# A change to a kernel

A Trainium2 kernel in Tile for eight cores. Each change is traced through the code before it is run; then its result is given, and at the end why.

## The inputs

From the reference program:

~~~python
D_MODEL = 1024
BATCH = 1
SEQ = 1024
DEPTH = 1
CHUNK = 64
Q_BLOCK = 128
EPS = 1e-6
DA_HEADS = 4
DA_HEAD_DIM = 64
DA_V_DIM = 2 * DA_HEAD_DIM
DA_QK = DA_HEADS * 2 * DA_HEAD_DIM
DA_WIDTH = DA_HEADS * DA_V_DIM
GDN_HEADS = 4
GDN_K_DIM = 128
GDN_V_DIM = 128
GDN_QK = GDN_HEADS * GDN_K_DIM
GDN_WIDTH = GDN_HEADS * GDN_V_DIM
CONV_WIDTH = 4
N_BRANCHES = 2
D_IN = 2 * DA_QK + 2 * DA_WIDTH + 2 * GDN_QK + 2 * GDN_WIDTH + 2 * GDN_HEADS + N_BRANCHES * D_MODEL
kernel_name = "hybrid_diffattn_gdn_gated_merge"
_drawn_inputs = setup_float32
def setup_float32(seed: int = 0) -> dict:
    key = jax.random.key(0)
    ks = jax.random.split(key, 16)
    f32 = jnp.float32
    x = jax.random.normal(ks[0], (BATCH, SEQ, D_MODEL), f32)
    norm_w = 1.0 + 0.02 * jax.random.normal(ks[1], (DEPTH, D_MODEL), f32)
    w_in = jax.random.normal(ks[2], (DEPTH, D_MODEL, D_IN), f32) * D_MODEL ** -0.5
    da_q_gain = 1.0 + 0.02 * jax.random.normal(ks[3], (DEPTH, DA_HEAD_DIM), f32)
    da_k_gain = 1.0 + 0.02 * jax.random.normal(ks[4], (DEPTH, DA_HEAD_DIM), f32)
    da_lambda = 0.1 * jax.random.normal(ks[5], (DEPTH, 4, DA_HEAD_DIM), f32)
    da_out_gain = 1.0 + 0.02 * jax.random.normal(ks[6], (DEPTH, DA_V_DIM), f32)
    gdn_conv_w = jax.random.normal(ks[7], (DEPTH, CONV_WIDTH, 2 * GDN_QK + GDN_WIDTH), f32) * CONV_WIDTH ** -0.5
    gdn_a_log = jnp.log(jax.random.uniform(ks[8], (DEPTH, GDN_HEADS), f32, 1.0, 16.0))
    dt = jnp.exp(jax.random.uniform(ks[9], (DEPTH, GDN_HEADS), f32, math.log(1e-3), math.log(1e-1)))
    gdn_dt_bias = dt + jnp.log(-jnp.expm1(-dt))
    gdn_norm_w = 1.0 + 0.02 * jax.random.normal(ks[10], (DEPTH, GDN_V_DIM), f32)
    w_up_da = jax.random.normal(ks[11], (DEPTH, DA_WIDTH, D_MODEL), f32) * DA_WIDTH ** -0.5
    w_up_gdn = jax.random.normal(ks[12], (DEPTH, GDN_WIDTH, D_MODEL), f32) * GDN_WIDTH ** -0.5
    w_out = jax.random.normal(ks[13], (DEPTH, D_MODEL, D_MODEL), f32) * D_MODEL ** -0.5
    return {"x": x, "norm_w": norm_w, "w_in": w_in, "da_q_gain": da_q_gain,
            "da_k_gain": da_k_gain, "da_lambda": da_lambda, "da_out_gain": da_out_gain,
            "gdn_conv_w": gdn_conv_w, "gdn_a_log": gdn_a_log, "gdn_dt_bias": gdn_dt_bias,
            "gdn_norm_w": gdn_norm_w, "w_up_da": w_up_da, "w_up_gdn": w_up_gdn, "w_out": w_out}
def setup_float32(seed=0):
    import zlib
    import numpy as np
    out = dict(_drawn_inputs(seed))
    spreads = {}
    factors = {'norm_w': 3.653,
     'da_q_gain': 8.0,
     'da_k_gain': 8.0,
     'da_lambda': 3.821,
     'da_out_gain': 8.0,
     'gdn_norm_w': 8.0}
    for name, (base, spread) in spreads.items():
        noise = np.random.default_rng([zlib.crc32(name.encode()), seed]).standard_normal(out[name].shape)
        drawn = base * np.exp(spread * noise) if base else spread * noise
        out[name] = __import__('jax').numpy.asarray(drawn.astype(out[name].dtype))
    for name, factor in factors.items():
        out[name] = (out[name] * factor).astype(out[name].dtype)
    return out
def setup_inputs():
    return {k: jnp.asarray(v).astype(jnp.bfloat16) for k, v in setup_float32(0).items()}
~~~

## The kernel

This version passes the check below. Parts that the changes do not touch are left out, as marked.

~~~python
import concourse.bass as bass
import concourse.tile as tile
from concourse import mybir
from concourse.masks import make_identity
from concourse.kernels.custom_comms.mesh import (
    tile_mesh_allgather_device,
    tile_mesh_alltoall_device,
)
BF = mybir.dt.bfloat16
F32 = mybir.dt.float32
F32R = mybir.dt.float32r
ACT = mybir.ActivationFunctionType
ALU = mybir.AluOpType
AX = mybir.AxisListType
# ... lines 15 to 25 left out
def row_stats(c):
    nc = c.nc
    for hf in range(2):
# ... lines 29 to 34 left out
        nc.vector.tensor_scalar(c.var[:, h], c.ssq[:, h], 1.0 / 1024, EPS, ALU.mult, ALU.add)
        rsqrt(c, c.r[:, h], c.var[:, h], 4)
def load_wo(c):
    c.nc.sync.dma_start(c.x[:], c.ins["w_out"][0].rearrange("(k p) d -> p k d", p=128))
def own_rows(c):
    nc = c.nc
    nc.scalar.activation(c.junk[:], c.xo[:], ACT.Square, accum_out=c.sso[:])
    nc.vector.tensor_scalar(c.varo[:], c.sso[:], 1.0 / 1024, EPS, ALU.mult, ALU.add)
    rsqrt(c, c.ro[:], c.varo[:], 1)
    nc.vector.tensor_scalar(c.xon[:], c.xo[:], c.ro[:], None, ALU.mult)
def param_columns(c, ps, tag):
    nc = c.nc
    pr = ps.tile([128, 32], BF, name="prt", tag=tag)
    nc.tensor.transpose(pr[:, 0 : c.NR], c.rows[0 : c.NR, :], c.idb[0 : c.NR, 0 : c.NR])
    nc.vector.tensor_copy(c.cols[:, 0 : c.NR], pr[:, 0 : c.NR])
def x_transposed(c, t, xT, ps, tag):
    nc = c.nc
    p = ps.tile([128, 8, 128], BF, name=f"xtp{t}", tag=tag)
    for k in range(8):
        nc.tensor.transpose(p[:, k, :], c.x[:, t, k * 128 : (k + 1) * 128], c.idb[:])
    dst = xT[:, :, t * 128 : (t + 1) * 128]
    if t % 2 == 0:
        nc.vector.tensor_copy(dst, p[:])
    else:
        nc.scalar.copy(dst, p[:])
def gates_in(c, ps, tag):
    nc = c.nc
    p = ps.tile([128, 8, 128], BF, name="xotp", tag=tag)
    for k in range(8):
        nc.tensor.transpose(p[:, k, :], c.xon[:, k * 128 : (k + 1) * 128], c.idb[:])
    mult(nc.vector, c.xoT[:], p[:], c.cols[:, 0:8].unsqueeze(2).broadcast_to([128, 8, 128]))
def gate_pair(c, ps, tag, g):
    nc = c.nc
    p = ps.tile([128, 2, 128], F32, name=f"gp{g}", tag=tag)
    for q in range(2):
        ct = g * 2 + q
        for k in range(8):
            nc.tensor.matmul(
                p[:, q, :], c.wg[:, k, ct * 128 : (ct + 1) * 128], c.xoT[:, k, :],
                start=(k == 0), stop=(k == 7),
            )
    nc.scalar.activation(c.tg[:, g * 2 : (g + 1) * 2, :], p[:], ACT.Tanh, scale=0.5)
def st(*chains, ev=None):
    return chains, ev
class Lanes:
    def __init__(self, start):
        self.free = dict.fromkeys("PAVG", start)
        self.events, self.lanes = {}, []
    def add(self, gen, at=0.0):
        self.lanes.append([gen, at, None])
    def run(self):
        while self.lanes:
            best = None
            for lane in self.lanes:
                if lane[2] is not None:
                    if lane[2] not in self.events:
                        continue
                    lane[1], lane[2] = max(lane[1], self.events[lane[2]]), None
                if lane[1] <= self.free["P"]:
                    best = lane
                    break
                if best is None or lane[1] < best[1]:
                    best = lane
            assert best is not None, [lane[2] for lane in self.lanes]
            try:
                got = next(best[0])
            except StopIteration:
                self.lanes.remove(best)
                continue
            if isinstance(got, str):
                best[2] = got
                continue
            end = best[1]
            for chain in got[0]:
                t = best[1]
                for op in chain.split():
                    t = max(t, self.free[op[0]]) + float(op[1:])
                    self.free[op[0]] = t
                    t += 0.12
                end = max(end, t)
            best[1] = end
            if got[1]:
                self.events[got[1]] = end
def da_arm(c):
    tc, nc = c.tc, c.nc
    V, S, G, T = nc.vector, nc.scalar, nc.gpsimd, nc.tensor
    with tc.sbuf_pool(name="da", bufs=1) as sb, tc.sbuf_pool(name="daw", bufs=2) as wk, \
            tc.psum_pool(name="dap", bufs=2) as ps, tc.psum_pool(name="das", bufs=2) as pss, \
            tc.manual_schedule():
        wh = sb.tile([128, 8, 512], F32R, name="wh")
        lt = sb.tile([128, 2, 64], F32, name="lt")
        nl = sb.tile([128, 2], F32, name="nl")
        nlam = sb.tile([128, 1], F32, name="nlam")
        gq = sb.tile([128, 1], F32, name="gq")
        ev = sb.tile([128, 8], F32, name="ev")
        rh = sb.tile([128, 8], F32, name="rh")
        xT = sb.tile([128, 8, 1024], F32R, name="xTr")
        vt = sb.tile([128, 8, 128], BF, name="vt")
        zg = sb.tile([128, 8, 128], BF, name="zg")
        QT = [sb.tile([128, 1024], F32R, name=f"QT{j}") for j in range(2)]
        KT = sb.tile([128, 1024], F32R, name="KT")
        def xtr(t):
            p = ps.tile([128, 8, 128], BF, name=f"xtp{t}", tag="A")
# ... lines 138 to 146 stand in the diff
        def stats_end(u):
            h = slice(u * 2, u * 2 + 2)
            V.tensor_scalar(c.var[:, h], c.ssq[:, h], 1.0 / 1024, EPS, ALU.mult, ALU.add)
            rsqrt(c, c.r[:, h], c.var[:, h], 2)
# ... lines 151 to 174 stand in the diff
        qns = {}
        def qnorm(t):
            qn = wk.tile([128, 4, 64], F32, name="qn")
            mult(V, qn[:], pjs[t][:], rnn[t][:].unsqueeze(2).broadcast_to([128, 4, 64]))
            qns[t] = qn
        def qk_t(t):
            pt = ps.tile([128, 2, 128], F32, name=f"qt{t}", tag="A")
            for a in range(2):
                T.transpose(pt[:, a, :], qns[t][:, 2 * a : 2 * a + 2].rearrange("p a b -> p (a b)"), c.idf[:])
            sl = slice(t * 128, (t + 1) * 128)
            S.activation(QT[0][0:64, sl], pt[0:64, 0, :], ACT.Copy, scale=gq[0:64, :])
            V.tensor_copy(KT[:, sl], pt[:, 1, :])
            V.tensor_scalar(QT[1][64:128, sl], pt[64:128, 0, :], gq[64:128, :], None, ALU.mult)
        Pt, sumt = {}, {}
        def scores(i):
            n = (i + 1) * 128
            sums = wk.tile([128, 2], F32, name="sums")
            ss, Ps = [], []
            for j in range(2):
                s = pss.tile([128, 1024], F32, name=f"s{i}{j}", tag="S")
                for c0 in range(0, n, 512):
                    w = min(512, n - c0)
                    last = c0 + w == n
                    T.matmul(s[:, c0 : c0 + w], QT[j][:, i * 128 : (i + 1) * 128], KT[:, c0 : c0 + w], start=True, stop=not last)
                    if last:
                        T.matmul(s[:, n - 64 : n], c.idb[:], c.negm[:], start=False, stop=True)
                nm = wk.tile([128, 1], F32, name=f"nm{j}")
                V.tensor_reduce(nm[:], s[:, 0:n], AX.X, ALU.max, negate=True)
                P = wk.tile([128, 1024], BF, name=f"P{j}")
                S.activation(P[:, 0:n], s[:, 0:n], ACT.Exp, bias=nm[:], accum_out=sums[:, j : j + 1])
                Ps.append(P)
            Pt[i], sumt[i] = Ps, sums
        Ds = {}
        def weights(i):
            rs = wk.tile([128, 2], F32, name="rs")
            V.reciprocal(rs[:], sumt[i][:])
            mult(V, rs[:, 1:2], rs[:, 1:2], nlam[:])
            D = []
            for j in range(2):
                d = wk.tile([128, 128], BF, name=f"D{j}")
                V.tensor_scalar(d[:], c.idb[:], rs[:, j : j + 1], None, ALU.mult)
                D.append(d)
            Ds[i] = D
        PTs, os, ons = {}, {}, {}
        def p_t(i):
            PT = wk.tile([128, 8, 128], BF, name="PT")
            for g in range(0, i + 1, 4):
                m = min(4, i + 1 - g)
                p = ps.tile([128, 4, 128], F32, name=f"pt{i}{g}", tag="A")
                for b in range(m):
                    ks = slice((g + b) * 128, (g + b + 1) * 128)
                    T.matmul(p[:, b, :], Pt[i][0][:, ks], Ds[i][0][:], start=True, stop=False)
                    T.matmul(p[:, b, :], Pt[i][1][:, ks], Ds[i][1][:], start=False, stop=True)
                (V.tensor_copy if g == 0 else S.copy)(PT[:, g : g + m, :], p[:, 0:m, :])
            PTs[i] = PT
        def pv(i):
            p = ps.tile([128, 128], F32, name=f"o{i}", tag="B")
            for b in range(i + 1):
                T.matmul(p[:], PTs[i][:, b, :], vt[:, b, :], start=(b == 0), stop=(b == i))
            osq = wk.tile([128, 128], BF, name="osq")
            on = wk.tile([128, 1], F32, name="on")
            o = wk.tile([128, 128], F32, name="oc")
            V.tensor_copy(o[:], p[:])
            S.activation(osq[:], p[:], ACT.Square, accum_out=on[:])
            G.tensor_scalar(on[:], on[:], 1.0 / 128, EPS, ALU.mult, ALU.add)
            rsqrt(c, on[:], on[:], 1)
            os[i], ons[i] = o, on
        ys = {}
        def gated(i):
            y = wk.tile([128, 128], BF, name="y")
            V.scalar_tensor_tensor(y[:], os[i][:], ons[i][:], zg[:, i], ALU.mult, ALU.mult)
            ys[i] = y
        def y_t(i):
            yt = ps.tile([128, 128], BF, name=f"yt{i}", tag="B")
            T.transpose(yt[:], ys[i][:], c.idb[:])
            V.tensor_copy(c.ysend[:, i, :], yt[:])
        G.memset(QT[0][64:128, :].bitcast(F32), 0.0)
        G.memset(QT[1][0:64, :].bitcast(F32), 0.0)
        def fold(j):
            for k in range(8):
                src = c.w[:, k, j : j + 2].rearrange("p a b -> p (a b)")
                dst = wh[:, k, j * 128 : (j + 2) * 128]
                if k % 2:
# ... lines 258 to 332 stand in the diff
    with tc.sbuf_pool(name="gd", bufs=1) as sb, tc.sbuf_pool(name="gdw", bufs=2) as wk, \
            tc.psum_pool(name="gdp", bufs=4) as ps, tc.psum_pool(name="gdb", bufs=2) as psb, \
            tc.psum_pool(name="gdc", bufs=1) as psc, tc.psum_pool(name="gdo", bufs=1) as pso, \
            tc.manual_schedule():
        xT = sb.tile([128, 8, 1024], BF, name="xTb")
        rbc = sb.tile([128, 1024], F32, name="rbc")
        rr = sb.tile([128, 8], F32R, name="rr")
        idr = sb.tile([128, 128], F32R, name="idr")
        ab = sb.tile([128, 8, 2], F32, name="ab")
        zr = sb.tile([128, 8, 128], BF, name="zr")
        zg = sb.tile([128, 8, 128], BF, name="zg2")
        adf = sb.tile([128, 2], F32, name="adf")
# ... lines 345 to 347 left out
        be = sb.tile([128, 8], F32, name="be")
        be2 = sb.tile([128, 8], F32, name="be2")
        g = sb.tile([128, 8], F32, name="g")
        egd = sb.tile([128, 1], F32, name="egd")
# ... lines 352 to 356 left out
        raw = sb.tile([128, 3, 1028], BF, name="raw")
# ... lines 358 to 375 left out
        slot = dict(Xd="a", XdT="b", X2="c", X2T="d", P2="e", X4="f", X4T="g", P4="a", X8T="b", T16="c", R16="d", Y16="f", T32="g", R32="a", Y32="e", T64="c", R64="d", Y64="b", R128="g", P1="h", nwT="h")
# ... lines 377 to 384 left out
        def tri(t, cmp, keep, fill, pattern, cm):
            G.memset(t[:], keep)
            G.affine_select(out=t[:], in_=t[:], compare_op=cmp, fill=fill, base=0, pattern=pattern, channel_multiplier=cm)
        def diags(j):
            for q in range(4 * j, 4 * j + 4):
                G.tensor_scalar(diag[:, q], c.idb[:], c.cols[:, 8 + q : 9 + q], None, ALU.mult)
        def block_mask(b):
            m = bd[b]
            G.memset(m[:], 1.0)
            v3 = m[:].rearrange("p (n b) -> p n b", b=b)
            G.affine_select(out=v3, in_=v3, compare_op=ALU.is_ge, fill=0.0, base=0, pattern=[[-b, 128 // b], [0, b]], channel_multiplier=1)
            G.affine_select(out=v3, in_=v3, compare_op=ALU.is_gt, fill=0.0, base=b, pattern=[[b, 128 // b], [0, b]], channel_multiplier=-1)
        def rstat(hf):
            h = slice(hf * 4, hf * 4 + 4)
            V.tensor_scalar(c.var[:, h], c.ssq[:, h], 1.0 / 1024, EPS, ALU.mult, ALU.add)
            rsqrt(c, c.r[:, h], c.var[:, h], 4)
        def rspread(hf):
            h = slice(hf * 4, hf * 4 + 4)
            V.tensor_copy(rr[:, h], c.r[:, h])
            p = ps.tile([128, 4, 128], F32, name=f"rb{hf}", tag="A")
            for q in range(4):
                t = hf * 4 + q
                T.matmul(p[:, q], rr[:, t : t + 1].broadcast_to([128, 128]), idr[:], start=True, stop=True)
# ... lines 408 to 417 stand in the diff
        tri(nmu, ALU.is_ge, 0.0, NEG, [[0, 1], [1, 128]], -1)
        G.memset(onesf[:], 1.0)
        G.memset(onesb[:], 1.0)
        G.memset(raw[:, :, 0:4], 0.0)
        pab = pso.tile([128, 8, 2], F32, name="pab", tag="O")
        def abproj(t):
            for k in range(8):
                T.matmul(pab[:, t], xT[:, k, t * 128 : (t + 1) * 128], c.wab[:, k], start=(k == 0), stop=(k == 7))
        for t in range(8):
            p = ps.tile([128, 8, 128], BF, name=f"xtp{t}", tag="A")
            for k in range(8):
                T.transpose(p[:, k, :], c.x[:, t, k * 128 : (k + 1) * 128], c.idb[:])
            V.tensor_copy(xT[:, :, t * 128 : (t + 1) * 128], p[:])
            if t == 0:
                param_columns(c, ps, "A")
                V.tensor_copy(idr[:], c.idf[:])
                diags(1)
            if t == 1:
                V.tensor_copy(Ur[:], U[:])
                mult(V, c.wab[:], c.wab[:], c.cols[:, 0:8].unsqueeze(2).broadcast_to([128, 8, 2]))
# ... lines 438 to 444 stand in the diff
            if t == 4:
                rstat(0)
        rstat(1)
        block_mask(16)
        wscale(1)
        abproj(6)
        abproj(7)
        load_wo(c)
        L8 = Lanes(16.0)
# ... lines 454 to 459 stand in the diff
            na = sb.tile([128, 8], F32, name="na")
            V.scalar_tensor_tensor(na[:], a[:], -1.0, a[:], ALU.mult, ALU.min)
            S.activation(be[:], ab[:, :, 1], ACT.Tanh, scale=0.5)
# ... lines 463 to 480 stand in the diff
            S.activation(eg[:], p[:], ACT.Exp)
            mult(V, beg[:], be[:], eg[:, 0])
            yield st("P.3 A.1 V.1", ev="eg")
            for hf in range(2):
                h4 = slice(hf * 4, hf * 4 + 4)
                hs = slice(hf * 512, (hf + 1) * 512)
                p = ps.tile([128, 4, 128], F32, name=f"gl{hf}", tag="A")
                T.matmul(p[:], Ur[:], gl[:, h4], start=True, stop=False)
                T.matmul(p[:], c.idb[:], nml[:].broadcast_to([128, 4, 128]), start=False, stop=True)
                S.activation(gml[:, h4], p[:], ACT.Exp)
                yield st("P.55 A.48", ev=f"gml{hf}")
            for hf in range(2):
# ... lines 493 to 495 left out
                p = ps.tile([128, 4, 128], F32, name=f"eb{hf}", tag="A")
                for q, t, sl in tiles(hf):
                    T.matmul(p[:, q], gr[:, t : t + 1].broadcast_to([128, 128]), Ur[:], start=True, stop=True)
                S.activation(egb[:, hs], p[:].rearrange("p a b -> p (a b)"), ACT.Exp)
                yield st("P.3 A.48", ev=f"egb{hf}")
                p = ps.tile([128, 4, 128], F32, name=f"gu{hf}", tag="A")
                T.matmul(p[:], c.idb[:], nmu[:].broadcast_to([128, 4, 128]), start=True, stop=False)
                for q in range(4):
                    T.matmul(p[:, q], gl[:, hf * 4 + q], Ur[:], start=False, stop=(q == 3))
                S.activation(gmu[:, h4], p[:], ACT.Exp)
                yield st("P.6 A.48", ev=f"gmu{hf}")
        k2s, q2s = {}, {}
        def lane_qkv(work):
            for j, hf in work:
                yield f"r{hf}"
                hs = slice(hf * 512, (hf + 1) * 512)
# ... lines 512 to 524 stand in the diff
                th = wk.tile([128, 512], BF, name="cth")
                S.activation(th[:], p[:], ACT.Tanh, scale=0.5)
                V.scalar_tensor_tensor((qT, kT, vT)[j][:, hs], th[:], 1.0, p[:], ALU.add, ALU.mult)
                if j == 1:
                    k2s[hf] = wk.tile([128, 512], BF, name="k2")
                    S.activation(k2s[hf][:], kT[:, hs], ACT.Square)
                if j == 0:
                    q2s[hf] = wk.tile([128, 512], BF, name="q2")
                    G.tensor_tensor(q2s[hf][:], qT[:, hs], qT[:, hs], ALU.mult)
                yield st("P1.05 A.48 V.6" + (" A.52" if j == 1 else ""), ev=f"{'qkv'[j]}{hf}")
        XT, Xm, Rm, Nw = {}, {}, {}, {}
        def lane_inverse(hf):
# ... lines 537 to 539 left out
            p = ps.tile([128, 4], F32, name=f"ssk{hf}", tag="A")
            for q, t, sl in tiles(hf):
                T.matmul(p[:, q : q + 1], k2s[hf][:, q * 128 : (q + 1) * 128], onesb[:], start=True, stop=True)
            V.tensor_scalar(ssp[:, h4], p[:], 4 * EPS, None, ALU.add)
# ... lines 544 to 547 left out
            G.tensor_tensor(vbs[:, h4], vbs[:, h4], be2[:, h4], ALU.mult)
            if hf == 0:
                block_mask(32)
                block_mask(64)
                G.tensor_tensor(lev[16][:], bd[32][:], bd[16][:], ALU.subtract)
                G.tensor_tensor(lev[32][:], bd[64][:], bd[32][:], ALU.subtract)
                G.tensor_scalar(lev[64][:], bd[64][:], -1.0, 1.0, ALU.mult, ALU.add)
            X, XT, Xd, XdT, P1 = mat("X"), mat("XT"), mat("Xd"), mat("XdT"), mat("P1")
            p = ps.tile([128, 4, 128], F32, name=f"KK{hf}", tag="A")
            for q, t, sl in tiles(hf):
                T.matmul(p[:, q], kT[:, sl], kT[:, sl], start=True, stop=True)
            for q, t, sl in tiles(hf):
                V.scalar_tensor_tensor(X[:, q], p[:, q], nbs[:, t : t + 1], gml[:, t], ALU.mult, ALU.mult)
            mult(V, Xd[:], X[:], bc4(bd[16]))
            yield st("P.3 V.3 V1.05 V.34", ev=f"kbs{hf}")
            p = ps.tile([128, 4, 128], BF, name=f"xt{hf}", tag="A")
            for q in range(4):
                T.transpose(p[:, q], X[:, q], c.idb[:])
            mult(V, XdT[:], p[:], bc4(bd[16]))
            S.copy(XT[:], p[:])
            V.tensor_tensor(P1[:], Xd[:], bc4(c.idb), ALU.add)
            Z = {}
            for b in (16, 32, 64):
                Z[b] = mat(f"Z{b}")
                G.tensor_tensor(Z[b][:], (XT if b < 64 else X)[:], bc4(lev[b]), ALU.mult)
            yield st("P.27 V.34 V.34", "A.48")
            def step(name, l, r, add=None, eng=None):
                p = ps.tile([128, 4, 128], F32, name=f"{name}{hf}", tag="A")
# ... lines 576 to 578 left out
                if add is not None:
                    V.tensor_tensor(o[:], p[:], add, ALU.add)
                elif eng is V:
                    V.tensor_copy(o[:], p[:])
                else:
                    S.copy(o[:], p[:])
# ... lines 585 to 587 left out
            yield st("P.27 A.48", "P.27 V.6")
            P2 = step("P2", X2T, P1, P1[:])
            X4 = step("X4", X2T, X2)
            X4T = step("X4T", X2, X2T)
            yield st("P.27 V.6", "P.27 A.48", "P.27 A.48")
            P4 = step("P4", X4T, P2, P2[:])
            X8T = step("X8T", X4, X4T, bc4(c.idb))
            yield st("P.27 V.6", "P.27 V.6")
            Tm = step("T16", X8T, P4)
            R = step("R16", P4, X8T, eng=V)
            yield st("P.27 A.48", "P.27 V.6")
            for b in (16, 32):
                Y = step(f"Y{b}", Z[b], Tm)
                yield st("P.27 A.48")
# ... lines 602 to 604 left out
                yield st("P.27 V.6", "P.27 V.6")
            Y = step("Y64", Z[64], R)
            yield st("P.27 A.48")
            R = step("R128", Tm, Y, R[:])
            Rm[hf] = R
            yield st("P.27 V.6")
            yield f"ops{hf}"
            nwT = mat("nwT")
            p = ps.tile([128, 4, 128], F32, name=f"wT{hf}", tag="A")
            for q in range(4):
                T.matmul(p[:, q], Ops[hf][0][:, q], R[:, q], start=True, stop=True)
            S.activation(nwT[:], p[:], ACT.Copy, scale=-1.0)
            Nw[hf] = nwT
            yield st("P.27 A.48", ev=f"inv{hf}")
        Ops = {}
        def lane_operands(hf):
# ... lines 621 to 625 left out
            p = ps.tile([128, 4, 128], BF, name=f"kt{hf}", tag="A")
# ... lines 627 to 629 left out
            for q, t, sl in tiles(hf):
                S.activation(kt[:, q], p[:, q], ACT.Copy, scale=eg[:, 1, t : t + 1])
            yield st("P.27 V.6", "A1.0")
# ... lines 633 to 635 left out
            p = ps.tile([128, 4, 128], F32, name=f"QK{hf}", tag="A")
# ... lines 637 to 640 left out
            yield st("P.27 V.6 V.34")
            yield f"v{hf}"
            p = ps.tile([128, 4, 128], BF, name=f"vt{hf}", tag="A")
            for q, t, sl in tiles(hf):
                T.transpose(p[:, q], vT[:, sl], c.idb[:])
            for q, t, sl in tiles(hf):
                S.activation(vb[:, q], p[:, q], ACT.Copy, scale=vbs[:, t : t + 1])
            p = ps.tile([128, 4], F32, name=f"ssq{hf}", tag="A")
            for q in range(4):
                T.matmul(p[:, q : q + 1], q2s[hf][:, q * 128 : (q + 1) * 128], onesb[:], start=True, stop=True)
            V.tensor_scalar(oe[:, h4], p[:], 4 * EPS, 128 * EPS, ALU.add, ALU.mult)
            yield st("P.27 A1.0", "P.1 V.1", ev=f"ops{hf}")
# ... lines 653 to 658 left out
        def lane_chain():
            st_ = None
            for hf in range(2):
# ... lines 662 to 664 left out
                po = pso.tile([128, 4, 128], F32, name=f"o{hf}", tag="O")
                for q, t, sl in tiles(hf):
                    pv = ring_slot()
                    T.matmul(pv, R[:, q], vb[:, q], start=True, stop=(t == 0))
                    if t:
                        T.matmul(pv, nwT[:, q], st_[:], start=False, stop=True)
                    vn = wk.tile([128, 128], BF, name="vn")
                    V.tensor_copy(vn[:], pv)
                    yield st("P.14 V.2")
                    if t < 7:
                        pst = ring_slot()
                        T.matmul(pst, kt[:, q], vn[:], start=True, stop=True)
                        nst = wk.tile([128, 128], BF, name="st")
                        if t:
                            V.scalar_tensor_tensor(nst[:], st_[:], eg[:, 2, t : t + 1], pst, ALU.mult, ALU.add)
                        else:
                            V.tensor_copy(nst[:], pst)
                    if t:
                        T.matmul(po[:, q], qd[:, sl], st_[:], start=True, stop=False)
                    T.matmul(po[:, q], AT[:, q], vn[:], start=(t == 0), stop=True)
                    if q == 0:
                        oc[hf] = wk.tile([128, 4, 128], F32, name="oc")
                    S.copy(oc[hf][:, q], po[:, q])
                    st_ = nst
                    yield st("P.21 V.26", "A.2", ev=f"o{t}")
        def lane_out(t):
            hf, q = t // 4, t % 4
# ... lines 692 to 698 stand in the diff
            rsqrt(c, on[:], on[:], 1)
            yield st("A.26 G.15 G.51")
            y = wk.tile([128, 128], BF, name="yo")
            V.scalar_tensor_tensor(y[:], o, on[:], zg[:, t], ALU.mult, ALU.mult)
            p = psb.tile([128, 128], BF, name=f"yt{t}", tag="B")
            T.transpose(p[:], y[:], c.idb[:])
            S.copy(c.ysend[:, t], p[:])
# ... lines 706 to 714 stand in the diff
                    t0 = hf * 4 + e * 2
                    p = psb.tile([128, 2, 128], F32, name=f"zp{hf}{e}", tag="B")
                    for q in range(2):
                        for k in range(8):
                            T.matmul(p[:, q], xT[:, k, (t0 + q) * 128 : (t0 + q + 1) * 128], c.w[:, k, 3], start=(k == 0), stop=(k == 7))
                    mult(V, zr[:, t0 : t0 + 2], p[:], c.r[:, t0 : t0 + 2].unsqueeze(2).broadcast_to([128, 2, 128]))
                    yield st("P1.1 V.33")
                zs = wk.tile([128, 4, 128], BF, name="zs")
                S.activation(zs[:], zr[:, h4], ACT.Tanh, scale=0.5)
                V.scalar_tensor_tensor(zs[:], zs[:], 1.0, zr[:, h4], ALU.add, ALU.mult)
                G.tensor_tensor(zg[:, h4], zs[:], bc4(c.gnw), ALU.mult)
                yield st("A.5 V.6 G1.1", ev="z" if hf else None)
        def lane_merge_gates():
            yield "own"
# ... lines 729 to 735 stand in the diff
                    lane_inverse(1), lane_qkv(((1, 0), (1, 1))), lane_qkv(((0, 0), (2, 0), (0, 1), (2, 1))), lane_operands(1),
                    lane_z(), lane_merge_gates()):
            L8.add(gen)
        G.tensor_scalar(c.gnw[:], c.gnw[:], 0.5, None, ALU.mult)
        L8.run()
def kernel(tc: tile.TileContext, ins: dict, outs: list) -> None:
    nc = tc.nc
    c = Ctx()
    c.tc, c.nc, c.ins = tc, nc, ins
    pid = nc.partition_id()
# ... lines 746 to 749 left out
    with tc.sbuf_pool(name="main", bufs=1) as sb:
# ... lines 751 to 754 left out
        c.cols = sb.tile([128, 32], F32, name="cols")
# ... lines 756 to 759 left out
        c.lamb = sb.tile([128, 4, 64], BF, name="lamb")
# ... lines 761 to 770 left out
        c.sso = sb.tile([128, 1], F32, name="sso")
        c.varo = sb.tile([128, 1], F32, name="varo")
        c.ro = sb.tile([128, 1], F32, name="ro")
        c.tg = sb.tile([128, 16, 128], BF, name="tg")
        c.wg = sb.tile([128, 8, 2048], BF, name="wg")
        wu = sb.tile([128, 8, 1024], BF, name="wu")
        wo = c.x
        c.idb = sb.tile([128, 128], BF, name="idb")
        c.idf = sb.tile([128, 128], F32, name="idf")
        c.negm = sb.tile([128, 64], BF, name="negm")
# ... lines 781 to 790 stand in the diff
            for d in range(2):
                A.dma_start(c.rows[20 + q : 21 + q, d * 64 : (d + 1) * 64], ins[nm][0:1, :])
        Q = nc.gpsimd
        for q in range(2):
            Q.dma_start(c.wab[:, :, q : q + 1], win[0, :, bass.ds(c.h + 4096 + 4 * q, 1)].rearrange("(k p) o -> p k o", p=128))
        Q.dma_start(c.ad[:, 0:1], ins["gdn_a_log"][0, bass.ds(c.h, 1)].partition_broadcast(128))
        Q.dma_start(c.ad[:, 1:2], ins["gdn_dt_bias"][0, bass.ds(c.h, 1)].partition_broadcast(128))
        Q.dma_start(c.lamb[:], ins["da_lambda"][0].rearrange("a b -> (a b)").partition_broadcast(128).rearrange("p (a b) -> p a b", a=4))
        Q.dma_start(c.og[:], ins["da_out_gain"][0, :].partition_broadcast(128))
        Q.dma_start(c.gnw[:], ins["gdn_norm_w"][0, :].partition_broadcast(128))
# ... lines 801 to 807 left out
        nc.gpsimd.affine_select(out=c.idf[:], in_=c.idf[:], compare_op=ALU.not_equal, fill=1.0, base=0, pattern=[[-1, 128]], channel_multiplier=1)
        nc.gpsimd.memset(c.negm[:], 0.0)
        nc.gpsimd.affine_select(out=c.negm[:], in_=c.negm[:], compare_op=ALU.is_ge, fill=NEG, base=-64, pattern=[[0, 64]], channel_multiplier=1)
        with tc.If(pid < 4) as cmp:
            da_arm(c)
        with cmp.Else():
            gdn_arm(c)
        with tc.psum_pool(name="fin", bufs=1) as ps, tc.sbuf_pool(name="finw", bufs=2) as wk, tc.sbuf_pool(name="fine", bufs=1) as fe:
            every = fe.tile([128, 8, 1024], BF, name="every")
            yr = fe.tile([128, 8, 128], BF, name="yr")
# ... lines 818 to 823 stand in the diff
                for br, p in enumerate((pa, pb)):
                    for q in range(4):
                        dt = g * 4 + q
                        for h in range(4):
                            nc.tensor.matmul(p[:, q], wu[:, br * 4 + h, dt * 128 : (dt + 1) * 128], yr[:, br * 4 + h, :], start=(h == 0), stop=(h == 3))
                m0 = wk.tile([128, 4, 128], F32, name="m0")
                m1 = wk.tile([128, 4, 128], F32, name="m1")
                nc.vector.scalar_tensor_tensor(m0[:], c.tg[:, g * 4 : g * 4 + 4], 1.0, pa[:], ALU.add, ALU.mult)
                nc.vector.scalar_tensor_tensor(m1[:], c.tg[:, 8 + g * 4 : 12 + g * 4], 1.0, pb[:], ALU.add, ALU.mult)
                nc.vector.tensor_tensor(mT[:, g * 4 : g * 4 + 4], m0[:], m1[:], ALU.add)
            for n in range(2):
                p = ps.tile([128, 512], F32, name=f"po{n}", tag=f"po{n}")
                for dt in range(8):
                    nc.tensor.matmul(p[:], mT[:, dt], wo[:, dt, n * 512 : (n + 1) * 512], start=(dt == 0), stop=(dt == 7))
                nc.vector.scalar_tensor_tensor(ob[:, n * 512 : (n + 1) * 512], p[:], 0.5, c.xo[:, n * 512 : (n + 1) * 512], ALU.mult, ALU.add)
            tile_mesh_allgather_device(tc, every[:], ob[:], "R p f -> S p R f", replica_groups=GROUPS)
            nc.sync.dma_start(outs[0][0].rearrange("(r p) d -> p r d", p=128), every[:])
~~~

## The check

Each version is built for the chip and then run in the instruction-level simulator with its race detector on. The run must end, and the outputs must be finite and agree with the reference within bounds. A version can fail by a data race, a semaphore race, a deadlock, NaN or inf, wrong values, a read of memory that it has not written, or a refusal by the build. The simulator fills memory that was never written with NaN and refuses most reads of bytes that still belong to an earlier tile. Tile gives a tile its slot at its first write; tiles of one tag take their slots in the order in which the code first writes them, while other ready work may be reordered; a deadlock over slots is found when the kernel is built. The race detector takes semaphore waits and drains, with what follows from them, as order. Queue order serves between TensorE's matmuls and transposes, except in the row-tile case below; on another engine it does not order a compute instruction's write after an earlier compute instruction's read, whatever the distance. It also counts as data races, when nothing orders them, two engines on one PSUM bank and 32-partition quadrant, reads included; two matmuls from different row tiles of one tiling mode into one bank and quadrant; and two Pool instructions in which different Q7 cores both read or both write the same 16 partitions, the cores being counted from each operand's start partition. A wait on an engine's compute instruction covers its earlier compute instructions. Most reads of SBUF or PSUM bytes last written under another tensor's name are refused, padding included.

## Change 1, to the kernel above

~~~diff
--- before.py
+++ after.py
@@ -138,9 +138,9 @@
             for k in range(8):
                 T.transpose(p[:, k, :], c.x[:, t, k * 128 : (k + 1) * 128], c.idb[:])
             dst = xT[:, :, t * 128 : (t + 1) * 128]
-            (S.copy if t % 2 else V.tensor_copy)(dst, p[:])
+            (V.tensor_copy if t < 3 else S.copy)(dst, p[:])
         def stats(t):
-            if t % 2:
+            if t == 3:
                 V.scalar_tensor_tensor(c.junk2[:], c.x[:, t, :], 1.0, c.x[:, t, :], ALU.mult, ALU.mult, accum_out=c.ssq[:, t : t + 1])
             else:
                 S.activation(c.junk[:], c.x[:, t, :], ACT.Square, accum_out=c.ssq[:, t : t + 1])
@@ -151,24 +151,28 @@
             V.tensor_scalar(ev[:, h], c.var[:, h], EPS, None, ALU.mult)
             V.tensor_scalar(rh[:, h], c.r[:, h], 0.5, None, ALU.mult)
         rnn, pjs = {}, {}
+        pjp = {}
         def proj(t):
             p = ps.tile([128, 512], F32, name=f"pj{t}", tag="B")
             for k in range(8):
                 T.matmul(p[:], xT[:, k, t * 128 : (t + 1) * 128], wh[:, k], start=(k == 0), stop=(k == 7))
+            pjp[t] = p
+        def proj_post(t):
+            p = pjp[t]
             sq = wk.tile([128, 4, 64], F32, name="sq")
             S.activation(sq[:], p[:, 0:256].rearrange("p (a b) -> p a b", a=4), ACT.Square)
             raw = wk.tile([128, 4, 64], F32, name="qkr")
             ss = wk.tile([128, 4], F32, name="ss")
             rn = wk.tile([128, 4], F32, name="rn")
-            S.copy(raw[:], p[:, 0:256].rearrange("p (a b) -> p a b", a=4))
             V.tensor_reduce(ss[:], sq[:], AX.X, ALU.add)
             V.tensor_scalar(ss[:], ss[:], 1.0 / 64, ev[:, t : t + 1], ALU.mult, ALU.add)
             rsqrt(c, rn[:], ss[:], 4)
-            S.activation(vt[:, t], p[:, 256:384], ACT.Copy, scale=c.r[:, t : t + 1])
             th = wk.tile([128, 128], BF, name="th")
             S.activation(th[:], p[:, 384:512], ACT.Tanh, scale=rh[:, t : t + 1])
             u = wk.tile([128, 128], F32, name="u")
             V.scalar_tensor_tensor(u[:], th[:], 1.0, p[:, 384:512], ALU.add, ALU.mult)
+            S.copy(raw[:], p[:, 0:256].rearrange("p (a b) -> p a b", a=4))
+            S.activation(vt[:, t], p[:, 256:384], ACT.Copy, scale=c.r[:, t : t + 1])
             G.tensor_scalar(u[:], u[:], rh[:, t : t + 1], 0.8, ALU.mult, ALU.mult)
             G.tensor_tensor(zg[:, t], u[:], c.og[:], ALU.mult)
             rnn[t], pjs[t] = rn, raw
@@ -258,75 +262,73 @@
                     S.activation(dst, src, ACT.Copy, scale=c.cols[:, k : k + 1])
                 else:
                     V.tensor_scalar(dst, src, c.cols[:, k : k + 1], None, ALU.mult)
-        def lane_x():
-            for t in range(8):
-                xtr(t)
-                if t == 0:
-                    param_columns(c, ps, "A")
-                stats(t)
-                if t % 2:
-                    stats_end(t // 2)
-                yield st("P.6 A.9" if t % 2 else "P.6 V1.13", "V1.14" if t % 2 else "A1.04", ev=f"x{t}")
-                if t == 1:
-                    yield "w"
-            load_wo(c)
-            own_rows(c)
-            yield st("A1.04 V.07 G.5 V.4", ev="own")
-        def lane_w():
-            yield "x1"
-            fold(0)
-            yield st("V1.04", "A1.6")
-            fold(2)
-            V.tensor_tensor(lt[:], c.lamb[:, 0:4:2, :], c.lamb[:, 1:4:2, :], ALU.mult)
-            V.tensor_reduce(nl[:], lt[:], AX.X, ALU.add)
-            S.activation(nl[:], nl[:], ACT.Exp)
-            V.scalar_tensor_tensor(gq[:], c.cols[:, 20:21], 0.125, c.cols[:, 21:22], ALU.mult, ALU.mult)
-            V.scalar_tensor_tensor(nlam[:], nl[:, 1:2], -0.2, nl[:, 0:1], ALU.add, ALU.subtract)
-            yield st("V1.04 V.5", "A1.6", ev="w")
-        def lane_proj(par):
-            yield "w"
-            for t in range(par, 8, 2):
-                yield f"x{t}"
-                yield f"x{t | 1}"
-                proj(t)
-                yield st("P2.1 A.26 V.34 V.13 G.98", "A.26 A.25 A.25 V.2 G.34 G.38")
-                qnorm(t)
-                qk_t(t)
-                yield st("V.34 P.26 V.2 V.26", "A.25", ev=f"qk{t}")
-        def lane_attend(i):
-            yield f"qk{i}"
-            if i >= 2:
-                yield f"done{i - 2}"
-            n = (i + 1) * 128
-            scores(i)
-            one = f"P{n * 0.00053 + 0.05:.2f} V{n / 960 + 0.07:.2f} A{n / 1200 + 0.25:.2f}"
-            yield st(one, one)
-            weights(i)
-            yield st("V.5")
-            p_t(i)
-            yield st(f"P{(i + 1) * 0.135:.2f} V.5" + (" A.5" if i > 3 else ""))
-            pv(i)
-            yield st(f"P{(i + 1) * 0.07:.2f} V.2 A.25 G.15 G.51")
-            gated(i)
-            y_t(i)
-            yield st("V.26 P.07 V.13", ev=f"done{i}")
-        def lane_gates():
-            yield "own"
-            yield "qk7"
-            gates_in(c, ps, "A")
-            yield st("P.6 V1.14")
-            for g in range(8):
-                gate_pair(c, ps, "B", g)
-                yield st("P1.1 A.3")
-        sched = Lanes(7.0)
-        for i in range(8):
-            sched.add(lane_attend(i))
-        sched.add(lane_w(), 12.5)
-        sched.add(lane_proj(0))
-        sched.add(lane_proj(1))
-        sched.add(lane_x(), 7.5)
-        sched.add(lane_gates())
-        sched.run()
+        xtr(0)
+        param_columns(c, ps, "A")
+        stats(0)
+        xtr(1)
+        stats(1)
+        stats_end(0)
+        fold(0)
+        xtr(2)
+        stats(2)
+        fold(2)
+        proj(0)
+        xtr(3)
+        proj_post(0)
+        stats(3)
+        stats_end(1)
+        proj(1)
+        V.tensor_tensor(lt[:], c.lamb[:, 0:4:2, :], c.lamb[:, 1:4:2, :], ALU.mult)
+        V.tensor_reduce(nl[:], lt[:], AX.X, ALU.add)
+        S.activation(nl[:], nl[:], ACT.Exp)
+        V.scalar_tensor_tensor(gq[:], c.cols[:, 20:21], 0.125, c.cols[:, 21:22], ALU.mult, ALU.mult)
+        V.scalar_tensor_tensor(nlam[:], nl[:, 1:2], -0.2, nl[:, 0:1], ALU.add, ALU.subtract)
+        qnorm(0)
+        qk_t(0)
+        proj_post(1)
+        for s in range(8):
+            scores(s)
+            if s:
+                pv(s - 1)
+            if s + 2 < 8:
+                proj(s + 2)
+            elif s == 6:
+                for g in range(2):
+                    gate_pair(c, ps, "B", g)
+            if s + 1 < 8:
+                qnorm(s + 1)
+            weights(s)
+            if s:
+                gated(s - 1)
+            if s + 1 < 8:
+                qk_t(s + 1)
+            if s:
+                y_t(s - 1)
+            if s <= 3:
+                xtr(s + 4)
+            if s == 0:
+                stats(4)
+                stats(5)
+                stats_end(2)
+            p_t(s)
+            if s + 2 < 8:
+                proj_post(s + 2)
+            if 1 <= s <= 2:
+                stats(s + 5)
+            if s == 2:
+                stats_end(3)
+            if s == 4:
+                load_wo(c)
+                own_rows(c)
+            if s == 5:
+                gates_in(c, ps, "A")
+        for g in range(2, 4):
+            gate_pair(c, ps, "B", g)
+        pv(7)
+        for g in range(4, 6):
+            gate_pair(c, ps, "A", g)
+        gated(7)
+        y_t(7)
 def gdn_arm(c):
     tc, nc = c.tc, c.nc
     V, S, G, T = nc.vector, nc.scalar, nc.gpsimd, nc.tensor
@@ -408,10 +410,10 @@
             S.copy(rbc[:, hf * 512 : (hf + 1) * 512], p[:].rearrange("p a b -> p (a b)"))
         def wscale(j):
             for k in range(8):
-                if j in (1, 0):
+                if j in (1, 0, 2):
                     V.tensor_scalar(c.w[:, k, j], c.w[:, k, j], c.cols[:, k : k + 1], None, ALU.mult)
                 else:
-                    S.activation(c.w[:, k, j], c.w[:, k, j], ACT.Copy, scale=c.cols[:, k : k + 1])
+                    G.tensor_scalar(c.w[:, k, j], c.w[:, k, j], c.cols[:, k : k + 1], None, ALU.mult)
         tri(U, ALU.is_ge, 1.0, 0.0, [[1, 128]], -1)
         tri(L, ALU.is_gt, 1.0, 0.0, [[-1, 128]], 1)
         tri(nml, ALU.is_gt, 0.0, NEG, [[0, 1], [-1, 128]], 1)
@@ -438,7 +440,7 @@
                 V.tensor_copy(adf[:], c.ad[:])
             if t >= 2:
                 abproj(t - 2)
-            if t in (2, 5):
+            if t in (3, 6):
                 V.scalar_tensor_tensor(c.junk2[:], c.x[:, t, :], 1.0, c.x[:, t, :], ALU.mult, ALU.mult, accum_out=c.ssq[:, t : t + 1])
             else:
                 S.activation(c.junk[:], c.x[:, t, :], ACT.Square, accum_out=c.ssq[:, t : t + 1])
@@ -454,6 +456,7 @@
         def lane_gates():
             rspread(0)
             yield st("V.07 P.3 A.48", ev="r0")
+            rspread(1)
             mult(V, ab[:], pab[:], c.r[:].unsqueeze(2).broadcast_to([128, 8, 2]))
             a = sb.tile([128, 8], F32, name="a")
             V.tensor_scalar(a[:], ab[:, :, 0], adf[:, 1:2], None, ALU.add)
@@ -463,18 +466,15 @@
             S.activation(adf[:, 0:1], adf[:, 0:1], ACT.Exp)
             S.activation(na[:], na[:], ACT.Exp)
             S.activation(na[:], na[:], ACT.Ln, bias=1.0)
-            S.activation(egd[:], adf[:, 0:1], ACT.Exp, scale=0.0)
             V.tensor_scalar(be[:], be[:], 0.5, 0.5, ALU.mult, ALU.add)
             V.tensor_scalar(nbe[:], be[:], -1.0, None, ALU.mult)
             V.tensor_scalar(be2[:], be[:], 0.5, None, ALU.mult)
-            yield st("V.6 A.3 A1.3 A.1")
-            rspread(1)
-            yield st("V.07 P.3 A1.28 A.48", ev="r1")
             V.scalar_tensor_tensor(a[:], a[:], 0.0, na[:], ALU.max, ALU.add)
             V.tensor_scalar(g[:], a[:], adf[:, 0:1], -1.0, ALU.mult, ALU.mult)
             V.tensor_copy(gr[:], g[:])
             mult(V, gl[:], L[:].unsqueeze(1).broadcast_to([128, 8, 128]), g[:].unsqueeze(2).broadcast_to([128, 8, 128]))
-            yield st("V.5 V1.14")
+            S.activation(egd[:], adf[:, 0:1], ACT.Exp, scale=0.0)
+            yield st("V.6 A1.6 V.5 V1.14", "P.3 A.48", ev="r1")
             p = ps.tile([128, 3, 8], F32, name="Gp", tag="A")
             for q, m in enumerate((U, L, onesf)):
                 T.matmul(p[:, q], m[:], g[:], start=True, stop=True)
@@ -512,13 +512,15 @@
                 if hf == 0 and j != 1:
                     wscale(j)
                     diags(j)
+                    if j == 2:
+                        wscale(3)
                 for e in range(2):
                     es = slice(hf * 512 + e * 256, hf * 512 + (e + 1) * 256)
                     p = psb.tile([128, 256], F32, name=f"pj{hf}{j}{e}", tag="B")
                     for k in range(8):
                         T.matmul(p[:], c.w[:, k, j], xT[:, k, es], start=(k == 0), stop=(k == 7))
                     mult(V, raw[:, j, 4 + es.start : 4 + es.stop], p[:], rbc[:, es])
-                    yield st(("A1.7 " if j == 2 else "V1.3 ") + "P1.1 V.33" if hf == 0 and j != 1 and e == 0 else "P1.1 V.33")
+                    yield st("V1.3 " + "P1.1 V.33" if hf == 0 and j != 1 and e == 0 else "P1.1 V.33")
                 p = psb.tile([128, 512], F32, name=f"cv{hf}{j}", tag="B")
                 for w in range(4):
                     T.matmul(p[:], diag[:, j * 4 + w], raw[:, j, hf * 512 + w + 1 : hf * 512 + w + 513], start=(w == 0), stop=(w == 3))
@@ -692,7 +694,7 @@
             yield f"o{t}"
             yield "z"
             o = oc[hf][:, q]
-            on = wk.tile([128, 1], F32, name="on")
+            on = sb.tile([128, 1], F32, name=f"on{t}")
             osq = wk.tile([128, 128], BF, name="osq")
             S.activation(osq[:], o, ACT.Square, accum_out=on[:])
             G.tensor_scalar(on[:], on[:], 1.0 / 128, oe[:, t : t + 1], ALU.mult, ALU.add)
@@ -706,9 +708,8 @@
             yield st("V.26 P.07 A.2")
         def lane_z():
             yield "k1"
-            wscale(3)
             own_rows(c)
-            yield st("A1.7 A1.04 V.07 G.5 V.4", ev="own")
+            yield st("A1.04 V.07 G.5 V.4", ev="own")
             for hf in range(2):
                 h4 = slice(hf * 4, hf * 4 + 4)
                 for e in range(2):
@@ -729,7 +730,7 @@
             yield "z"
             gates_in(c, psb, "B")
             yield st("P.6 V1.14")
-            for gi in range(8):
+            for gi in range(6):
                 gate_pair(c, psb, "B", gi)
                 yield st("P1.1 A.3")
         for gen in (lane_gates(), lane_chain(), *[lane_out(t) for t in range(8)], lane_inverse(0), lane_operands(0),
@@ -781,10 +782,12 @@
         c.ysend = sb.tile([128, 8, 128], BF, name="ysend")
         A = nc.scalar
         A.dma_start(c.rows[0:8, :], ins["norm_w"][0].rearrange("(k p) -> k p", p=128))
-        for t in range(8):
+        for t in range(4):
             nc.sync.dma_start(c.x[:, t, :], x[t * 128 : (t + 1) * 128, :])
         for j in (1, 0, 3, 2):
             nc.sync.dma_start(c.w[:, :, j, :], win[0, :, bass.ds(off + 512 * j, 128)].rearrange("(k p) c -> p k c", p=128))
+        for t in range(4, 8):
+            nc.sync.dma_start(c.x[:, t, :], x[t * 128 : (t + 1) * 128, :])
         for j in range(3):
             A.dma_start(c.rows[8 + 4 * j : 12 + 4 * j, :], ins["gdn_conv_w"][0, :, bass.ds(c.h * 128 + 512 * j, 128)])
         for q, nm in enumerate(("da_q_gain", "da_k_gain")):
@@ -818,6 +821,8 @@
             mT = fe.tile([128, 8, 128], BF, name="mT")
             ob = fe.tile([128, 1024], BF, name="ob")
             tile_mesh_alltoall_device(tc, yr[:], c.ysend[:], replica_groups=GROUPS)
+            for g in range(6, 8):
+                gate_pair(c, ps, f"po{g - 6}", g)
             for g in range(2):
                 pa = ps.tile([128, 4, 128], F32, name=f"ua{g}", tag=f"ua{g}")
                 pb = ps.tile([128, 4, 128], F32, name=f"ub{g}", tag=f"ub{g}")
~~~

### Trace

1. The diff, in order.
 - `xtr`: the copy engine by `t < 3`. `stats`: VectorE only at t=3.
 - `proj` is split; `proj_post` holds the reads of `pj{t}` (tag B) and moves the `raw` and `vt` copies later.
 - The DA lanes become a straight list over tags A, B, S. Gate pairs 0-5 stay, 4 and 5 in tag A.
 - `wscale`: j=2 on VectorE, j=3 on Pool; `wscale(3)` moves from `lane_z` to `lane_qkv`. GDN stats on VectorE at t=3, 6.
 - `lane_gates`: `rspread(1)` earlier, `egd` later, one yield fewer.
 - `on{t}` moves into pool `gd`. GDN gate pairs become 0-5. x rows 4-7 load after `c.w`.
 - The tail runs gate pairs 6 and 7 in tags `po0`, `po1`.

2. DA prologue: is each byte written before its first read? `stats_end(0)` follows `stats(0)` and `stats(1)`, giving `ev`, `rh`, `r` for rows 0, 1. `param_columns` precedes `fold(0)`, which reads `c.cols`. `fold(0)` and `fold(2)` fill wh columns 0-255 and 256-511 before `proj(0)`. `xtr(0..3)` precede `proj(0)`, `proj(1)`. `gq` precedes `qk_t(0)`, and `nlam` precedes `weights(0)`. `proj_post(1)` needs `ev[:,1]`, already written. Every read has its writer above it.

3. DA loop, first, middle and last trips.
 - s=0: `scores(0)` reads KT[0:128], written by `qk_t(0)`. `proj(2)` reads xT block 2. `xtr(4)`; stats 4, 5; `stats_end(2)`. `proj_post(2)` uses `stats_end(1)`.
 - s=2: `pv(1)` reads PTs[1] and vt 0, 1. `proj(4)` uses `xtr(4)` of trip 0. `stats(7)`, then `stats_end(3)`. `proj_post(4)` uses `stats_end(2)`.
 - s=4: `proj(6)` uses `xtr(6)` of trip 2, and `proj_post(6)` uses `stats_end(3)`. `load_wo` overwrites c.x after `xtr(7)` (trip 3) and `stats(7)` (trip 2), so Tile sees those reads first.
 - s=5: `proj(7)` and `proj_post(7)`; `gates_in` uses xon of trip 4.
 - s=6: gate pairs 0, 1 read xoT. s=7: `scores(7)` uses `qk_t(7)` of trip 6; `pv(6)`, `p_t(7)`. After the loop `pv(7)`, `gated(7)`, `y_t(7)`.
 No index is missing: `pv`, `gated` and `y_t` cover 0-7.

4. Can tag B deadlock now that `pj` outlives its function? A live `pj{s+2}` runs from `proj` to `proj_post` in the same trip. B order: pj0 (released by `proj_post(0)`), pj1 (released before the loop), pj2 (trip 0), o0, pj3, yt0, o1, pj4, yt1. o0's readers are in `pv(0)`, ahead of yt0. While pj3 is live, yt0 takes o0's slot; o1 follows `proj_post(3)`. At most two are live at once. At the tail gp0, gp1, yt5, o6, yt6, gp2, gp3, o7, yt7 each release before the second next. Tag A tiles are written and read inside one call each. No cycle.

5. The two-slot `wk` tiles: `qkr` and `rn` of t are last read by `qnorm(t)`. `proj_post(2)` in trip 0 reuses t=0's slots, read by `qnorm(0)` before the loop. PT of i is read by `pv(i)` in trip i+1, before `p_t(i+1)`. `on`, `oc` and `sums` die within the trip. PSUM: A and B two banks each, S two slots of two banks, eight in all, as before.

6. `proj_post` on a PSUM bank: ScalarE reads p[:, 384:512] for `th`, VectorE reads the same for `u`, then ScalarE reads columns 0-383. Can VectorE and ScalarE reads collide? The Trainium skill's PSUM page counts read against read as a collision within one bank and quadrant. Tile serializes any pair of two engines on one bank within a tensor, and all these reads are of one tile, so semaphores order them.

7. Does `wscale(3)` come before the matmuls in `lane_z` that read `c.w[:, k, 3]`? Only the emission order in `Lanes` decides, since `lane_z` waits on `k1` and no longer scales. All engines start at 16.0.
 - `lane_gates`: r0 = 17.21; its second step gives P=17.51, V=21.41, A=20.01, r1 = 21.53.
 - K lane (1,0), e=0: P 18.61, lane 21.86. Q lane (0,0) runs `wscale(0)`: P 24.26, lane 24.83.
 - gates `eg`: 25.12. K e=1: 26.23. gates `gml0`: 26.93. Q e=1: 27.88. gates `gml1`: 28.58. K convolution: k0 = 30.99, P 28.91.
 - gates waits for `q0`. Q convolution: q0 = 32.19, P 29.96.
 - `lane_inverse(0)` at about 30.99 if its unprinted wait is k0: P 31.29, V 34.00. K (1,1), e=0: P 32.39, lane 34.45. gates `egb0`: 33.41, P 32.69.
 - Q at 32.19 is now ready: it waits `r0`, long met, and emits `wscale(2)`, `diags(2)`, `wscale(3)`. K still owes e=1 and its convolution before k1.
 Unprinted waits shift times a little, but the margin holds: k1 lies later than Q's 32.19, and Q stands before `lane_z` in the list, so when `lane_z` is eligible Q is too and is picked first. The scaling is emitted first, and Tile then orders matmul after write.

8. Pool operand legality of `wscale(3)`: SBUF in and out, [128,1] scalar, the form `diags` already uses. All operands start at partition 0, so each core keeps its own 16 partitions. The j=2 loop is a plain VectorE instruction.

9. GDN stats: `rstat(0)` at t=4 needs ssq columns 0-3, and column 3 is written at t=3. Column 6 comes before `rstat(1)`. `rspread(1)` follows `rstat(1)`, and its A tile is read by `S.copy` in the call. `lane_qkv` for hf=1 waits r1, emitted after that copy. `egd` still reads a finite `adf` with scale 0.0; `g`, `gr` and `gl` follow their inputs.

10. `on{t}`: do eight tiles in a one-slot pool share? `QT0` and `QT1` live together in such a pool by name, so distinct names get distinct slots. ScalarE's accumulator writes it before Pool reads it. Growth is a few hundred bytes; the total cannot be formed.

11. Tail: pairs 6, 7 write tg[:, 12:16], read by `m1` at g=1, and pairs 0-5 cover 0-11 in both arms. `xoT` is written in both arms (`gates_in`). gp6 is 1 KiB in a bank that `po0` later fills; its only reader is the Tanh, emitted before `po0`, and `po0` depends on mT, hence on that Tanh. Six banks are in use. The moved x loads are tracked tile writes.

12. Weighing: no fault was found on any printed line. The riskiest new access is the z projection's read of `c.w[:, k, 3]`, closed by Q's place ahead of `lane_z` and its readiness at 32.19 before k1. Residual doubt sits in unprinted waits and SBUF space. The forecast is a pass.

Verdict before the run: it passes the check (chance of passing: 83 in 100).

### Result

The version passed the check.

## Why change 1 passed

A near version deadlocked:

~~~text
concourse.bass_interp.DeadlockException: Deadlock detected!
Tile on_2256 (needed by I-2258, InstActivation from kernel.py::699) is waiting for a slot of tag 'on' (without tag= or offset=, a tile's tag is its name) of pool 'gdw' (bufs=2); all of that tag's slots are held by on_2236, on_2241.
If the tiles on a line above must be live at the same time, raise bufs= for their tag or give some of them another tag.
Core 0, ins I-2259, InstTensorScalarPtr from kernel.py::700 deadlocked waiting for instruction I-2258, InstActivation from kernel.py::699 to complete in instruction I-2259
[cut]
~~~

From that version to this one:

~~~diff
--- before.py
+++ after.py
@@ -695,5 +695,5 @@
             yield "z"
             o = oc[hf][:, q]
-            on = wk.tile([128, 1], F32, name="on")
+            on = sb.tile([128, 1], F32, name=f"on{t}")
             osq = wk.tile([128, 128], BF, name="osq")
             S.activation(osq[:], o, ACT.Square, accum_out=on[:])
~~~

The place most easily broken is `lane_out`. Its first step writes `on` with `accum_out=on[:]`, rewrites it on Pool and in `rsqrt`, then yields. The last reader, `V.scalar_tensor_tensor(y[:], o, on[:], zg[:, t], ...)`, is emitted in the next step. Every lane waits for both `o{t}` and `z`, so several can become ready together, and `Lanes` may emit three first steps before any second step.

With `on = wk.tile([128, 1], F32, name="on")` the pool `gdw` has `bufs=2`. The message shows it: `on_2256` waits for a slot of tag 'on', all held by `on_2236` and `on_2241`, and I-2259, the Pool scaling, waits for I-2258, the Square activation. The held tiles likely wait for readers emitted later; the full cycle is not printed, nor is the engine of `rsqrt`.

The message states the rule: without `tag=` or `offset=`, a tile's tag is its name. `name=f"on{t}"` gives eight tags in `sb`, so none waits for another. `osq` stays in `wk`, but only its activation accesses it, and `y` is written and read in one step.

The original kernel had the two-slot line and passed. Only the emission order protected it; its exact order is not printed.

On a chip. No chip run of this version is shown, and a pass in the simulator leaves that open.

The trace in hindsight. The forecast was right. Step 10 decided it by finding that distinct names get distinct slots, but it tested only sharing and writer before reader. It never ran `lane_out` across its yield, so the slot deadlock that the line prevents went unnamed, and step 12 ranked the z projection as riskiest instead. Step 1 is false: "one yield fewer"; `lane_gates` loses three yields and gains one, so two fewer. Step 2 is false in one clause: it puts `xtr(0..3)` before `proj(0)`, but `xtr(3)` is emitted after `proj(0)`; no harm follows, because `proj(0)` reads only block 0 of xT. The schedule times of step 7 rest on a guessed wait of `lane_inverse(0)` and left-out waits. Step 10 left the space total open. The pass settles that space suffices and that the emission order of `wscale(3)` is sound in this build.

To carry over. When a hand-ordered schedule of lanes changes, count for each rotating tile how many lanes can emit its first write before any emits its last read, and compare that with the slots of its tag.
